# A change to a kernel

A Trainium2 kernel in raw Bass. Each change is traced through the code before it is run; then its result is given, and at the end why.

## The inputs

From the reference program:

~~~python
D_MODEL = 1024
BATCH = 1
SEQ = 256
DEPTH = 2
CHUNK = 64
N_MIXERS = 2
N_ATTN_LAYERS = (DEPTH + 1) // 2
N_REC_LAYERS = DEPTH // 2
N_HEADS = 16
HEAD_DIM = D_MODEL // N_HEADS
LEFT_CHUNKS = 8
BAND_CHUNKS = LEFT_CHUNKS + 1
BAND = BAND_CHUNKS * CHUNK
MAX_REL_DIST = 128
N_REL = 2 * MAX_REL_DIST + 1
NEG_INF = -1e30
D_RNN = D_MODEL
N_RG_BLOCKS = 8
RG_BLOCK = D_RNN // N_RG_BLOCKS
CONV_WIDTH = 4
RG_C = 8.0
D_FF = 4 * D_MODEL
RMS_EPS = 1e-6
DEPTH_2 = 1
HEAD_DIM_2 = 64
ATTN_WIDTH = D_MODEL // 2
N_ATTN_HEADS = ATTN_WIDTH // HEAD_DIM_2
N_KV_HEADS = 2
KV_WIDTH = N_KV_HEADS * HEAD_DIM_2
WINDOW = 128
BLOCK = 128
ROPE_THETA = 500000.0
ROTARY_DIM = HEAD_DIM_2 // 4
POOL_WINDOWS = (2, 4, 8, 16)
N_POOL_GROUPS = len(POOL_WINDOWS)
POOL_WIDTH = D_MODEL // 2
POOL_GROUP_WIDTH = POOL_WIDTH // N_POOL_GROUPS
MIX_WIDTH = ATTN_WIDTH + POOL_WIDTH
IN_WIDTH = ATTN_WIDTH + 2 * KV_WIDTH + POOL_WIDTH
D_FF_2 = 2816
EPS = 1e-6
_drawn_inputs = setup_inputs
def setup_inputs(seed=0):
    out = dict(first_inputs(seed))
    for name, value in second_inputs(seed + 1).items():
        if name != "x":
            out[name + "_2"] = value
    return out
def setup_inputs(seed=0):
    import zlib
    import numpy as np
    out = dict(_drawn_inputs(seed))
    spreads = {}
    factors = {'rec_b_ga': 28.226,
     'rec_b_gx': 8.0,
     'rec_b_o': 4.418,
     'sink_logits_2': 30.501,
     'ffn2_norm_2': 3.067}
    for name, (base, spread) in spreads.items():
        noise = np.random.default_rng([zlib.crc32(name.encode()), seed]).standard_normal(out[name].shape)
        drawn = base * np.exp(spread * noise) if base else spread * noise
        out[name] = jnp.asarray(drawn.astype(out[name].dtype))
    for name, factor in factors.items():
        out[name] = (out[name] * factor).astype(out[name].dtype)
    return out
~~~

## The kernel

This version passes the check below. Parts that the changes do not touch are left out, as marked.

~~~python
from dataclasses import dataclass, field
import numpy as np
import concourse.bass as bass
from concourse import mybir
F32 = mybir.dt.float32
F32R = mybir.dt.float32r
BF16 = mybir.dt.bfloat16
ACT = mybir.ActivationFunctionType
ALU = mybir.AluOpType
P = 128
S = 256
T = S // P
D = 1024
KB = D // P
EPS = 1e-6
HD = 64
QSCALE = HD ** -0.5
N_HEADS, CHUNK, MAX_REL = 16, 64, 128
CONV = 4
D_FF, D_FF_2 = 4096, 2816
# ... lines 21 to 26 stand in the diff
PIECE = 2048
RING = 3
RAW = 6
LOOK = RING - 1
# ... lines 31 to 34 left out
L0, M0, L1, M1, F1, X2, F2 = range(7)
# ... lines 36 to 52 left out
N_V, N_QK, N_WO = 0, 4, 12
FM0 = Ffn(M0, 16, 1, 16, 0)
N_REC, N_RO = 48, 56
FM1 = Ffn(M1, 60, 1, 16, 16)
FF1 = Ffn(F1, 92, 2, 11, 32)
N_MIX, N_OUT = 125, 130
FF2 = Ffn(F2, 134, 2, 11, 43)
TOTAL = 167
G_NU2 = 32
def bcast(ap, *dims):
    return bass.AP(tensor=ap.tensor, offset=ap.offset, ap=[list(ap.ap[0])] + [list(d) for d in dims])
def pair(ap):
    return ap.rearrange("p (b s) -> p b s", b=2)
def r32(ap):
    return ap.bitcast(F32)
def build(nc, A, out):
# ... lines 69 to 71 left out
    w_hi = [sb(f"w_hi{i}", [P, PIECE], F32R) for i in range(RING)]
    w_lo = [sb(f"w_lo{i}", [P, PIECE], F32R) for i in range(RING)]
    h = sb("h", [P, T, D])
    xT_hi, xT_lo = sb("xT_hi", [P, KB, S], F32R), sb("xT_lo", [P, KB, S], F32R)
    z_hi, z_lo = sb("z_hi", [P, 3, 2 * S], F32R), sb("z_lo", [P, 3, 2 * S], F32R)
    rms = sb("rms", [P, S])
    ident, ones = sb("ident", [P, P]), sb("ones", [P, S])
    zeros = sb("zeros", [P, P], BF16)
    diag = sb("diag", [P, T, P])
    rstd, rstd2, var = sb("rstd", [P, T]), sb("rstd2", [P, T]), sb("var", [P, T])
# ... lines 82 to 88 left out
    pool_w = sb("pool_w", [P, PG, P])
    tiny = sb("tiny", [P, 6, 4])
    sink = sb("sink", [P, HEADS_2])
    vbuf = sb("v", [P, T, D])
    work_bytes = 47 * 1024
    work = nc.alloc_sbuf_tensor("work", [P, work_bytes // 4], F32)
    bank = [nc.alloc_psum_tensor(f"bank{i}", [P, 512], F32)[:, :] for i in range(8)]
    acc = [[bank[0], bank[1]], [bank[2], bank[3]]]
    def at(kib, *shape):
        n, o = int(np.prod(shape)), int(kib * 256)
        assert (o + n) * 4 <= work_bytes, (kib, shape)
        v = work[:, o:o + n]
        if len(shape) == 1:
            return v
        names = "abcd"[:len(shape)]
        return v.rearrange(f"p ({' '.join(names)}) -> p {' '.join(names)}", **dict(zip(names, shape)))
# ... lines 105 to 107 left out
    def col(name, k):
        return cols[:, col_at[name] + k:col_at[name] + k + 1]
    def vec(name, i=0):
        return cols[:, col_at[name] + i * KB:col_at[name] + (i + 1) * KB]
    sem = nc.alloc_semaphore
    landed = [sem(f"landed{i}") for i in range(RAW)]
    hi_done, lo_done, used = sem("hi_done"), sem("lo_done"), sem("used")
# ... lines 115 to 123 stand in the diff
    acc_done, h_added, ss_done = sem("acc_done"), sem("h_added"), sem("ss_done")
    turned, xhi_done, xlo_done = sem("turned"), sem("xhi_done"), sem("xlo_done")
    ss_both, var_done, rstd_done, diag_done, spread_done, rms_done = (sem(n) for n in (
        "ss_both", "var_done", "rstd_done", "diag_done", "spread_done", "rms_done"))
    hn_done, hn_ss, hn_var, hn_rstd, rstd_both = (sem(n) for n in ("hn_done", "hn_ss", "hn_var", "hn_rstd", "rstd_both"))
    v_closed, last_closed = sem("v_closed"), sem("last_closed")
    z_t, z_f, zhi_done, zlo_done = sem("z_t"), sem("z_f"), sem("zhi_done"), sem("zlo_done")
    z_g, z_s = sem("z_g"), sem("z_s")
    sp_step, sp_exp, er_near, er_far, bias_done, v_done, qk_left = (sem(n) for n in (
        "sp_step", "sp_exp", "er_near", "er_far", "bias_done", "v_done", "qk_left"))
    oT_turned, mix_hi, mix_lo = sem("oT_turned"), sem("mix_hi"), sem("mix_lo")
    conv_pad, x_left, y_left, conv_first, conv_tap, gates_done, r_done, ig_done, nt_done, bx_done = (sem(n) for n in (
        "conv_pad", "x_left", "y_left", "conv_first", "conv_tap", "gates_done", "r_done", "ig_done", "nt_done",
        "bx_done"))
# ... lines 138 to 146 stand in the diff
        "last_h", "last_ss", "last_sum", "last_var", "last_root", "last_r", "last_hn", "last_left", "last_right"))
    def u_src(w, c):
        return w.rearrange("(k p) c -> p k c", p=P)[:, :, c:c + 2 * P]
    def d_src(w, r):
        return w[r:r + 2 * P, :].rearrange("(k p) c -> p k c", p=P)
    def ffn_pieces(ups, down, pairs):
        order = [u_src(w, 0) for w in ups]
        for p in range(1, pairs):
# ... lines 155 to 162 stand in the diff
    pieces += ffn_pieces([A["w1"][0]], A["w2"][0], FM0.pairs)
    pieces += [u_src(A["w_in"], m * 2 * P) for m in range(8)]
# ... lines 165 to 171 stand in the diff
    vec_rows = at(0, 2, P)
# ... lines 173 to 179 stand in the diff
    gains = [vec("norm_mix0"), vec("norm_mlp0"), vec("norm_mix1"), vec("norm_mlp1"), gg, vec("mix_norm"),
             vec("ffn2_norm")]
    acc_scale = [None, 1.0, 1.0, 1.0, 1.0, 0.5, 1.0]
    tmp = [at(0, 2 * S), at(2, 2 * S), at(4, 2 * S)]
    table, er = at(4, FAR + 1), at(5.5, ER)
    sp = [at(7 + i / 16, KB) for i in range(6)]
    qT, kT, bias = at(24, KB, S), at(32, KB, S), at(8, N_HEADS, S)
    er_dram = nc.dram_tensor("er_scratch", [N_HEADS, ER], F32, kind="Internal").ap()
    BP = S + CONV - 1
    xb, xc, rr, nt = at(4, KB, BP), at(13, KB, S), at(21, KB, S), at(29, KB, S)
# ... lines 190 to 199 stand in the diff
    mx, nm, sm, rc, sd, es = (tiny[:, i, :] for i in range(6))
    class Heads:
        def __init__(self, name, pairs, widths, q, k, v, masks, pt, pp, sinks):
            self.pairs, self.widths, self.q, self.k, self.v, self.masks = pairs, widths, q, k, v, masks
# ... lines 204 to 206 left out
            self.tiles = [(t, kt) for t in range(T) for kt in range(widths[t] // P)]
            self.qkhi, self.qklo, self.s, self.tm, self.nm, self.ex, self.tr, self.pt0, self.pt1, self.pv, self.rc, \
                self.oo = (sem(f"{name}_{k}") for k in ("qkhi", "qklo", "s", "tm", "nm", "ex", "tr", "pt0", "pt1",
# ... lines 210 to 215 stand in the diff
               [at(3, 384), at(4.5, 384)], [at(0, 384), at(1.5, 384)], False)
    a2 = Heads("a2", HEADS_2 // 2, [S, S], q2, k2, v2, lambda j, hd, t: mask2[:, t, :],
               [at(34, 2 * S), at(44, 2 * S)], [at(0, 2 * S), at(2, 2 * S)], True)
# ... lines 219 to 222 left out
    def two(ap):
        return bcast(ap, [0, 2], [1, S])
    def row_bcast(a, n):
        return bass.AP(tensor=a.tensor, offset=a.offset, ap=[[0, P], [1, n]])
    def sync(e):
        for t in range(T):
            e.dma_start(h[:, t, :], A["x"][t * P:(t + 1) * P, :]).then_inc(x_in[t], 16)
        for n, src in enumerate(pieces):
            if n >= RAW:
                e.wait_ge(lo_done, n - RAW + 1)
            dst = raw[n % RAW].rearrange("p (k c) -> p k c", k=src.shape[1])
            e.dma_start(dst, src).then_inc(landed[n % RAW], 16)
# ... lines 235 to 242 left out
    def scalar(e):
        def hi(n):
            e.wait_ge(landed[n % RAW], 16 * (n // RAW + 1))
            if n >= RING:
                e.wait_ge(used, n - RING + 1)
            e.activation(w_hi[n % RING], raw[n % RAW], ACT.Copy).then_inc(hi_done, 1)
# ... lines 249 to 260 left out
        def turn(j, later):
            for t in range(T):
                square(j, 0, t)
            for k in range(4):
                x_hi(j, k)
            hi(later)
            for t in range(T):
                square(j, 1, t)
            for k in range(4, KB):
                x_hi(j, k)
# ... lines 271 to 305 left out
        def split_qk(a, j):
            for x, xh in ((a.q, qk_home(j)[0][0]), (a.k, qk_home(j)[0][1])):
                if j >= 2:
                    e.wait_ge(a.s, 2 * j - 2)
                e.activation(xh, x[:, j, :], ACT.Copy).then_inc(a.qkhi, 1)
# ... lines 311 to 321 left out
        def copy_turned(a, j):
            n = len(a.tiles) * P
            e.wait_ge(a.tr, 2 * j + 2)
            if j:
                e.wait_ge(a.pv, j)
            e.activation(a.pt[1][:, 0:n], bank[7][:, 0:n], ACT.Copy).then_inc(a.pt1, 1)
        def heads_to_xT(slot, dst, k):
            e.wait_ge(oT_turned, k + 1)
            e.activation(xT_hi[:, 2 * slot:2 * slot + 2, :], pair(dst), ACT.Copy).then_inc(mix_hi, 1)
# ... lines 331 to 341 left out
        for half in range(2):
# ... lines 343 to 395 left out
        def mixed(p):
# ... lines 397 to 400 left out
            for n in (2 * p, 2 * p + 1):
# ... lines 402 to 404 left out
                else:
                    e.wait_ge(used, N_REC + 8)
                e.activation(xT_hi[:, n, :], xc[:, n, :], ACT.Copy).then_inc(mix_hi, 1)
# ... lines 408 to 413 left out
        for n in range(KB):
            e.activation(rr[:, n, :], rr[:, n, :], ACT.Exp, scale=spn[:, n:n + 1]).then_inc(a_done, 1)
# ... lines 416 to 423 left out
        for n in (N_RO + 2, N_RO + 3, N_RO + 4):
            hi(n)
        turn(M1, N_RO + 3 + LOOK)
        feed_forward(FM1)
# ... lines 428 to 469 stand in the diff
        feed_forward(FF2)
        for t in range(T):
            for half in range(2):
                i = 2 * t + half
# ... lines 474 to 480 left out
            e.activation(res[:, t, 0:HALF], hn[:, t, 0:HALF], ACT.Copy,
                         scale=rstd[:, t:t + 1]).then_inc(last_left, 1)
    def vector(e):
        def lo(n):
            e.wait_ge(hi_done, n + 1)
            e.tensor_tensor(w_lo[n % RING], raw[n % RAW], r32(w_hi[n % RING]), ALU.subtract).then_inc(lo_done, 1)
        def add(j, n_next, half, t):
            here = slice(half * HALF, (half + 1) * HALF)
            if (half, t) == (1, 1):
                e.wait_ge(used, n_next)
# ... lines 491 to 523 left out
        def spread(j):
            e.wait_ge(spread_done, j + 1)
            e.tensor_copy(rms, bank[7][:, 0:S]).then_inc(rms_done, 1)
# ... lines 527 to 596 left out
        def split_qk(a, j):
            (q_hi, k_hi), (q_lo, k_lo) = qk_home(j)
            for i, (x, xh, xl) in enumerate(((a.q, q_hi, q_lo), (a.k, k_hi, k_lo))):
                e.wait_ge(a.qkhi, 2 * j + i + 1)
                e.tensor_tensor(xl, x[:, j, :], r32(xh), ALU.subtract).then_inc(a.qklo, 1)
        def mask_and_max(a, j, hd):
# ... lines 603 to 611 left out
            if a.sinks:
                mine = sink[:, 2 * j + hd:2 * j + hd + 1]
# ... lines 614 to 618 left out
            if j:
                e.wait_ge(a.ex, 2 * j + hd - 1)
            e.tensor_scalar(nm[:, c], mx[:, c], -1.0, None, ALU.mult).then_inc(a.nm, 1)
        def recips(a, j):
            e.wait_ge(a.ex, 2 * j + 2)
            if a.sinks:
                e.wait_ge(a.es, j + 1)
                e.tensor_tensor(sm, sm, es, ALU.add).then_inc(a.sa, 1)
                e.wait_ge(a.sa, j + 1)
            if j:
                e.wait_ge(a.oo, j)
            e.reciprocal(rc, sm).then_inc(a.rc, 1)
        def copy_turned(a, j):
            n = len(a.tiles) * P
            e.wait_ge(a.tr, 2 * j + 1)
            if j:
                e.wait_ge(a.pv, j)
            e.tensor_copy(a.pt[0][:, 0:n], bank[7][:, 0:n]).then_inc(a.pt0, 1)
        def store_o(a, j):
            e.wait_ge(a.pv, j + 1)
            e.wait_ge(a.rc, j + 1)
# ... lines 640 to 646 stand in the diff
            e.wait_ge(mix_hi, k + 1)
            e.tensor_tensor(xT_lo[:, here, :], pair(dst), r32(xT_hi[:, here, :]), ALU.subtract).then_inc(mix_lo, 1)
        def sp0():
# ... lines 650 to 685 left out
        def beside(a, j, first_waits=()):
            if j:
                recips(a, j - 1)
                copy_turned(a, j - 1)
            for hd in range(2):
                mask_and_max(a, j, hd)
# ... lines 692 to 828 left out
        turn(F1, FF1.n0)
        feed_forward(FF1)
        turn(X2, N_MIX)
        def mix_leave(m, dst, scale=1.0):
# ... lines 833 to 919 stand in the diff
        for t in range(T):
            for half in range(2):
                if (t, half) == (1, 1):
                    e.wait_ge(used, TOTAL)
                else:
                    e.wait_ge(last_closed, 2 * t + half if t else 1)
                here = slice(half * HALF, (half + 1) * HALF)
                e.scalar_tensor_tensor(out=h[:, t, here], in0=acc[t][half], scalar=0.5, in1=h[:, t, here],
                                       op0=ALU.mult, op1=ALU.add).then_inc(last_h, 1)
                e.wait_ge(last_h, 2 * t + half + 1)
# ... lines 930 to 935 left out
            e.tensor_tensor(v, ssq[:, 2 * t:2 * t + 1], ssq[:, 2 * t + 1:2 * t + 2], ALU.add).then_inc(last_sum, 1)
            e.wait_ge(last_sum, t + 1)
            e.tensor_scalar(v, v, 1.0 / D, EPS, ALU.mult, ALU.add).then_inc(last_var, 1)
            e.wait_ge(last_root, t + 1)
            e.reciprocal(rstd[:, t:t + 1], root[:, t:t + 1]).then_inc(last_r, 1)
# ... lines 941 to 943 left out
    def gpsimd(e):
        def rstds(j):
            e.wait_ge(var_done, j + 1)
            e.tensor_tensor(rstd, var, minus_half, ALU.pow).then_inc(rstd_done, 1)
# ... lines 948 to 999 left out
        e.wait_ge(ss_done, 4 * L1 + 4)
        for t in range(T):
            e.tensor_tensor(h[:, t, :], h[:, t, :], bo, ALU.add).then_inc(h_bo, 1)
        rstds(M1)
        e.dma_start(nf, row_bcast(A["norm_final"], D)).then_inc(in_norm_final, 16)
# ... lines 1005 to 1032 stand in the diff
        def split(n):
            e.wait_ge(hi_done, n + 1)
            e.wait_ge(lo_done, n + 1)
        def u_block(n, k, dst):
            whi = w_hi[n % RING].rearrange("p (k c) -> p k c", k=KB)
            wlo = w_lo[n % RING].rearrange("p (k c) -> p k c", k=KB)
            for b in range(2):
                o, cut = dst[:, b * S:(b + 1) * S], slice(b * P, (b + 1) * P)
                e.matmul(o, whi[:, k, cut], xT_hi[:, k, :], start=(k == 0 and b == 0), stop=False,
                         skip_group_check=True)
                e.matmul(o, whi[:, k, cut], xT_lo[:, k, :], start=False, stop=False, skip_group_check=True)
                last = e.matmul(o, wlo[:, k, cut], xT_hi[:, k, :], start=False, stop=(k == KB - 1),
                                skip_group_check=True)
            return last
        def u_piece(n, dst, between=None):
            split(n)
            for k in range(KB):
                mm = u_block(n, k, dst)
                if k == KB - 1:
                    mm.then_inc(used, 1)
                if between and k in between:
                    between[k]()
        def d_part(n, lhs, t, kks, halves, first=False, last=False):
            whi = w_hi[n % RING].rearrange("p (k c) -> p k c", k=2)
            wlo = w_lo[n % RING].rearrange("p (k c) -> p k c", k=2)
            for kk in kks:
                xhi, xlo = lhs(kk, t)
                for x, ws in ((xhi, (whi, wlo)), (xlo, (whi,))):
                    for w in ws:
                        for half in halves:
                            mm = e.matmul(acc[t][half], x, w[:, kk, half * 512:(half + 1) * 512],
                                          start=(first and kk == 0 and x is xhi and w is whi),
                                          stop=(last and kk == 1 and x is xlo), skip_group_check=True)
            return mm
        def d_piece(n, lhs, first=False):
            split(n)
            d_part(n, lhs, 0, (0, 1), (0, 1), first)
            d_part(n, lhs, 1, (0, 1), (0, 1), first).then_inc(used, 1)
        def from_xT(i):
            return lambda kk, t: (xT_hi[:, 2 * i + kk, t * P:(t + 1) * P], xT_lo[:, 2 * i + kk, t * P:(t + 1) * P])
        def from_z(s):
            return lambda kk, t: (z_hi[:, s, kk * S + t * P:kk * S + (t + 1) * P],
                                  z_lo[:, s, kk * S + t * P:kk * S + (t + 1) * P])
        def turn(j, k):
            for t in range(T):
                if j:
                    e.wait_ge(h_added, 4 * (j - 1) + 2 * (k // 4) + t + 1)
                else:
                    e.wait_ge(x_in[t], 16)
                if t == 0 and k >= 4:
# ... lines 1083 to 1097 stand in the diff
            d_part(n1, lhs1, 1, (0, 1), (0, 1)).then_inc(used, 1)
            d_part(n2, lhs2, 1, (0, 1), (0,), last=True).then_inc(closed, 1)
            d_part(n2, lhs2, 1, (0, 1), (1,), last=True).then_inc(used, 1)
        def first_u_piece(j, n, dst):
            split(n)
            for k in range(KB):
                e.wait_ge(xlo_done, KB * j + k + 1)
                mm = u_block(n, k, dst)
# ... lines 1106 to 1108 left out
            mm.then_inc(used, 1)
        def spread(j):
            for t in range(T):
                e.wait_ge(diag_done, 2 * j + t + 1)
                sp_ = e.matmul(bank[7][:, t * P:(t + 1) * P], ones[:, 0:P], diag[:, t, :], start=True, stop=True)
            sp_.then_inc(spread_done, 1)
        def feed_forward(f, j_next):
# ... lines 1116 to 1138 left out
            one, two = ((f.down(x), from_z(x % f.bufs)) for x in (p - 1, p))
            z_ready(p - 1)
            split(one[0])
            if j_next is None:
                d_part(*one, 0, (0, 1), (0, 1))
                z_ready(p)
                split(two[0])
                d_part(*two, 0, (0, 1), (0, 1), last=True).then_inc(last_closed, 1)
                closing_tokens(one, two, last_closed)
            else:
# ... lines 1149 to 1155 stand in the diff
            for hd in range(2):
                r = slice(hd * HD, (hd + 1) * HD)
                if j:
                    e.wait_ge(a.tm, 4 * j + 2 * hd - 2)
                for t in range(T):
                    dst, w, tok = bank[4 + hd][:, a.cut(t)], a.widths[t], slice(t * P, (t + 1) * P)
                    e.matmul(dst, q_hi[r, tok], k_hi[r, 0:w], start=True, stop=False)
                    e.matmul(dst, q_hi[r, tok], k_lo[r, 0:w], start=False, stop=False)
                    mm = e.matmul(dst, q_lo[r, tok], k_hi[r, 0:w], start=False, stop=True)
                mm.then_inc(a.s, 1)
        def turn_weights(a, j, hd):
            e.wait_ge(a.ex, 2 * j + hd + 1)
            if hd:
                e.wait_ge(a.pt0, j + 1)
            elif j:
                e.wait_ge(a.pt1, j)
            for i, (t, kt) in enumerate(a.tiles):
                o = a.off[t] + kt * P
                tr = e.transpose(bank[7][:, i * P:(i + 1) * P], a.pp[hd][:, o:o + P], ident)
            tr.then_inc(a.tr, 1)
        def apply_weights(a, j):
            e.wait_ge(a.pt0, j + 1)
            e.wait_ge(a.pt1, j + 1)
            if j:
                e.wait_ge(a.oo, j)
            for hd in range(2):
# ... lines 1182 to 1190 stand in the diff
            for i in range(4):
                tr = e.transpose(dst[:, i * P:(i + 1) * P], a.o[:, 2 * m + i // 2, i % 2, :], ident)
            tr.then_inc(oT_turned, 1)
# ... lines 1194 to 1205 left out
        one, two = (N_V + 2, from_xT(2)), (N_V + 3, from_xT(3))
# ... lines 1207 to 1210 left out
        d_part(*two, 0, (0, 1), (0, 1), last=True).then_inc(v_closed, 1)
        closing_tokens(one, two, v_closed)
        spread(L0)
        def qk_piece(m, steps=()):
            n, dst = N_QK + m, bank[1 + m % 3]
# ... lines 1216 to 1253 left out
        e.wait_ge(mix_lo, 2)
        d_part(N_WO, from_xT(0), 1, (0, 1), (0, 1), True).then_inc(used, 1)
# ... lines 1256 to 1262 left out
        d_part(N_WO + 1, from_xT(1), 1, (0, 1), (0, 1)).then_inc(used, 1)
        e.wait_ge(mix_lo, 3)
        apply_weights(a1, 6)
        one, two = (N_WO + 2, from_xT(2)), (N_WO + 3, from_xT(3))
        split(N_WO + 2)
        d_part(*one, 0, (0, 1), (0,))
        turn_weights(a1, 7, 0)
        turn_weights(a1, 7, 1)
        d_part(*one, 1, (0, 1), (0,))
        apply_weights(a1, 7)
# ... lines 1273 to 1279 stand in the diff
            e.wait_ge(conv_tap, 3 * n + 3)
            if n >= 4:
                e.wait_ge(ig_done, n - 3)
            e.matmul(dst[:, 0:S], gate_w[:, 0, n, :], xc[:, n, :], start=True, stop=True)
            e.matmul(dst[:, S:2 * S], gate_w[:, 1, n, :], xc[:, n, :], start=True, stop=True).then_inc(gates_done, 1)
# ... lines 1285 to 1288 left out
        for m in range(2, 6):
            n, dst = N_REC + m, bank[[6, 4, 5, 6][m - 2]]
# ... lines 1291 to 1293 left out
            for k in range(KB):
                mm = u_block(n, k, dst)
                if k == KB - 1:
                    mm.then_inc(used, 1)
# ... lines 1298 to 1305 left out
        for k in range(KB):
            u_block(N_REC + 7, k, bank[4]).then_inc(xT_read if k < KB - 1 else used, 1)
        for i in range(2):
            e.wait_ge(mix_lo, 4 + 2 * i + 2)
            d_piece(N_RO + i, from_xT(i), first=(i == 0))
        one, two = (N_RO + 2, from_xT(2)), (N_RO + 3, from_xT(3))
        e.wait_ge(mix_lo, 4 + 6)
        split(N_RO + 2)
# ... lines 1314 to 1396 stand in the diff
        def _(e):
            sync(e)
        @block.scalar
# ... lines 1400 to 1410 left out
def shape_constants():
# ... lines 1412 to 1415 left out
    rope = np.zeros((P, 2, S), f)
# ... lines 1417 to 1424 left out
    mats = np.zeros((P, 5, P), f)
    for a in range(2):
        s = slice(a * HD, (a + 1) * HD)
        mats[s, 0, s] = rot
        for g in range(KV_2):
            mats[g * HD:(g + 1) * HD, 1 + 2 * g, s] = np.eye(HD, dtype=f)
            mats[g * HD:(g + 1) * HD, 2 + 2 * g, s] = rot
    qpos = np.arange(T)[None, :, None] * P + np.arange(P)[:, None, None]
# ... lines 1433 to 1444 stand in the diff
    def flat(name, *shape):
        return np.ascontiguousarray(inputs[name]).reshape(shape)
    nm, nl = inputs["norm_mix"], inputs["norm_mlp"]
# ... lines 1448 to 1468 left out
    A = {k: nc.dram_tensor(f"in_{k}", a.shape, F32, kind="ExternalInput").ap() for k, a in arrays.items()}
# ... lines 1470 to 1473 left out
~~~

## The check

Each version is built for the chip and then run in the instruction-level simulator with its race detector on. The run must end, and the outputs must be finite and agree with the reference within bounds. A version can fail by a data race, a semaphore race, a deadlock, NaN or inf, wrong values, a read of memory that it has not written, or a refusal by the build. The simulator fills memory that was never written with NaN and refuses most reads of bytes that still belong to an earlier tile. The race detector takes semaphore waits and drains, with what follows from them, as order. Queue order serves between TensorE's matmuls and transposes, except in the row-tile case below; on another engine it does not order a compute instruction's write after an earlier compute instruction's read, whatever the distance. It also counts as data races, when nothing orders them, two engines on one PSUM bank and 32-partition quadrant, reads included; two matmuls from different row tiles of one tiling mode into one bank and quadrant; and two Pool instructions in which different Q7 cores both read or both write the same 16 partitions, the cores being counted from each operand's start partition. A wait on an engine's compute instruction covers its earlier compute instructions. Most reads of SBUF or PSUM bytes last written under another tensor's name are refused, padding included.

## Change 1, to the kernel above

~~~diff
--- before.py
+++ after.py
@@ -21,6 +21,7 @@
 HEADS_2, KV_2, WINDOW, ROT, THETA = 8, 2, 128, 16, 500000.0
 POOL_WINDOWS = (2, 4, 8, 16)
 PG = len(POOL_WINDOWS)
+BAND0 = P - max(POOL_WINDOWS) // 2
 NEG = -1e30
 ER, FAR = 384, 2 * MAX_REL
 TERMS = 9
@@ -115,9 +116,9 @@
     x_in = [sem(f"x_in{t}") for t in range(T)]
     vec_in = [sem(f"vec_in{g}") for g in range(2)]
     in_rel, in_bias, in_gate_a, in_gate_x, in_pool_w, in_sink, in_b_o, in_norm_final, in_norm_last, \
-        in_rope, in_mats, in_mask2, in_inv = (sem(f"in_{n}") for n in (
+        in_rope, in_mats, in_mask2, in_pool_m = (sem(f"in_{n}") for n in (
             "rel", "bias", "gate_a", "gate_x", "pool_w", "sink", "b_o", "norm_final", "norm_last", "rope", "mats",
-            "mask2", "inv"))
+            "mask2", "pool_m"))
     er_out, out_done = sem("er_out"), sem("out_done")
     consts = sem("consts")
     vec_turned, cols_done = sem("vec_turned"), sem("cols_done")
@@ -138,9 +139,8 @@
     a_done, sq_done, m_done, mult_done, b_dve, b_pool, hs_done, y_done, o_done, xT_read, h_bo = (sem(n) for n in (
         "a_done", "sq_done", "m_done", "mult_done", "b_dve", "b_pool", "hs_done", "y_done", "o_done", "xT_read",
         "h_bo"))
-    mix_left, csum_zero, cs_scan, cs_tail, d_done, e_done, mean_done, pool_done, k_rot, v_turned, v2_done = (
-        sem(n) for n in ("mix_left", "csum_zero", "cs_scan", "cs_tail", "d_done", "e_done", "mean_done", "pool_done",
-                         "k_rot", "v_turned", "v2_done"))
+    mix_left, pc_closed, pc_left, pool_d, d_left, k_rot, v_turned, v2_done = (sem(n) for n in (
+        "mix_left", "pc_closed", "pc_left", "pool_d", "d_left", "k_rot", "v_turned", "v2_done"))
     kc_done, k2_done, qcos_done, q_rot, qsin_done, q2_done, pool_y = (sem(n) for n in (
         "kc_done", "k2_done", "qcos_done", "q_rot", "qsin_done", "q2_done", "pool_y"))
     last_h, last_ss, last_sum, last_var, last_root, last_r, last_hn, last_left, last_right = (sem(n) for n in (
@@ -155,8 +155,9 @@
             order += [u_src(w, p * 2 * P) for w in ups]
             order.append(d_src(down, (p - 1) * 2 * P))
         return order + [d_src(down, (pairs - 1) * 2 * P)]
-    MIX_COL = [512, 0, 768, 256, 1024]
-    OUT_ROW = [2, 0, 3, 1]
+    def pool_src(i):
+        return A["w_in2"][i * 4 * P:(i + 1) * 4 * P, 768:1280].rearrange("(k p) c -> p k c", p=P)
+    OUT_ROW = [2, 3, 0, 1]
     pieces = [d_src(A["w_qkv"][:, 2 * D:3 * D], i * 2 * P) for i in range(4)]
     pieces += [u_src(A["w_qkv"], m % 2 * D + m // 2 * 2 * P) for m in range(8)]
     pieces += [d_src(A["w_o"], i * 2 * P) for i in range(4)]
@@ -165,7 +166,7 @@
     pieces += [d_src(A["rec_w_o"], i * 2 * P) for i in range(4)]
     pieces += ffn_pieces([A["w1"][1]], A["w2"][1], FM1.pairs)
     pieces += ffn_pieces([A["f1_gate"], A["f1_up"]], A["f1_down"], FF1.pairs)
-    pieces += [u_src(A["w_in2"], c) for c in MIX_COL]
+    pieces += [u_src(A["w_in2"], 512), u_src(A["w_in2"], 0), pool_src(0), pool_src(1), u_src(A["w_in2"], 256)]
     pieces += [d_src(A["w_out"], i * 2 * P) for i in OUT_ROW]
     pieces += ffn_pieces([A["f2_gate"], A["f2_up"]], A["f2_down"], FF2.pairs)
     assert len(pieces) == TOTAL
@@ -173,7 +174,7 @@
     VEC_ROWS = [P, ncols - P]
     junk = at(0, 2 * T, HALF)
     turn_banks = [[bank[i] for i in {L0: (5, 6, 7, 4), X2: (6, 7, 4, 5)}.get(j, (6, 7, 0, 2))] for j in range(7)]
-    MIX_BANK = [0, 2, 3, 1, 2]
+    MIX_BANK = {0: 0, 1: 2, 4: 0}
     a_ = vec("a_param")
     spp, spn, gg = extra[:, 0:KB], extra[:, KB:2 * KB], extra[:, 2 * KB:3 * KB]
     conv_bias = extra[:, 3 * KB:]
@@ -190,10 +191,12 @@
     ig, sq = [at(37 + i, S) for i in range(2)], [at(39 + i, S) for i in range(2)]
     bo = at(41, D)
     nf = at(8, D)
-    q2, k2, v2 = at(24, 4, S), at(28, 4, S), vbuf.rearrange("p t (a b) -> p t a b", a=2)[:, :, 0, :]
+    q2, k2, v2 = at(24, 4, S), at(28, 4, S), vbuf[:, :, 0:P]
     cs_t, mats, mask2 = at(18, 2, S), at(20, 5, P), at(32, T, S)
-    pc, csums, dd = at(4, PG, S), [at(8, S + 17), at(22.5, S + 17)], [at(i, S) for i in (10, 11, 12, 13)]
-    inv, kv = at(36, PG, 2, S), at(12, 2 * S)
+    pcT, dT, pool_m = at(4, T, 4 * P), at(8, PG, S), at(36, T, PG, S)
+    kv = at(12, 2 * S)
+    pc_bank, d_bank, y_bank = [bank[1], bank[3]], [bank[1], bank[3]], [bank[2], bank[1]]
+    k_bank, rot_bank = [bank[4], bank[0]], [bank[6], bank[5]]
     qf, tq = at(14, 2 * S), at(16, 2 * S)
     cos, sin = cs_t[:, 0, :], cs_t[:, 1, :]
     res, hn = at(16, T, D), at(24, T, D)
@@ -210,6 +213,11 @@
                                                        "pv", "rc", "o"))
             if sinks:
                 self.sd, self.es, self.sa = (sem(f"{name}_{k}") for k in ("sd", "es", "sa"))
+        def values(self, j, hd):
+            if self.sinks:
+                g = (2 * j + hd) // (HEADS_2 // KV_2)
+                return slice(g * HD, (g + 1) * HD), 0
+            return slice(j * P, (j + 1) * P), hd * HD
         def cut(self, t):
             return slice(self.off[t], self.off[t] + self.widths[t])
     a1 = Heads("a1", KB, [P, S], qT, kT, vbuf, lambda j, hd, t: bias[:, 2 * j + hd, 0:[P, S][t]][:, ::-1],
@@ -428,42 +436,54 @@
         turn(F1, FF1.n0 - 1 + LOOK)
         feed_forward(FF1)
         turn(X2, N_MIX - 1 + LOOK)
-        hi(N_MIX + LOOK)
+        def pc_leave(t):
+            if t == 0:
+                e.wait_ge(pc_closed, 1)
+            else:
+                e.wait_ge(used, N_MIX + 4)
+            e.activation(pcT[:, t, :], pc_bank[t], ACT.Copy, scale=rstd[:, t:t + 1]).then_inc(pc_left, 1)
+        def d_leave(p):
+            e.wait_ge(pool_d, p + 1)
+            e.activation(dT[:, 2 * p:2 * p + 2, :], pair(d_bank[p]), ACT.Copy).then_inc(d_left, 1)
+        def pool_split(p, homes):
+            e.wait_ge(pool_y, 2 * p + 2)
+            if p:
+                e.wait_ge(used, N_MIX + 5)
+            for i in range(2):
+                e.activation(homes[i], y_bank[p][:, i * S:(i + 1) * S], ACT.Copy,
+                             scale=col("pool_scale", 2 * p + i)).then_inc(mix_hi, 1)
+        hi(N_MIX + 2)
+        hi(N_MIX + 3)
         e.wait_ge(v_turned, 2)
         for t in range(T):
-            for g in range(KV_2):
-                e.activation(v2[:, t, g * 4 * HD:(g + 1) * 4 * HD].rearrange("p (r d) -> p r d", d=HD),
-                             bcast(bank[7][:, t * P + g * HD:t * P + (g + 1) * HD], [0, 4], [1, HD]),
-                             ACT.Copy).then_inc(v2_done, 1)
-        hi(N_MIX + 1 + LOOK)
-        hi(N_MIX + 2 + LOOK)
+            e.activation(v2[:, t, :], bank[7][:, t * P:(t + 1) * P], ACT.Copy).then_inc(v2_done, 1)
+        hi(N_MIX + 4)
         e.wait_ge(q2_done, 1)
         split_qk(a2, 0)
         split_qk(a2, 1)
-        hi(N_MIX + 3 + LOOK)
+        hi(N_OUT)
         exps(a2, 0)
-        hi(N_MIX + 4 + LOOK)
+        e.wait_ge(rstd_done, X2 + 1)
+        pc_leave(0)
+        pc_leave(1)
         copy_turned(a2, 0)
         exps(a2, 1)
-        def pool_split(p):
-            e.wait_ge(pool_y, 2 * p + 2)
-            e.wait_ge(used, N_MIX + 5)
-            for g in (2 * p, 2 * p + 1):
-                src = bank[3 if p == 0 else 5][:, (g % 2) * S:(g % 2 + 1) * S]
-                e.activation(xT_hi[:, g + 2 * p, :], src, ACT.Copy, scale=col("pool_scale", g)).then_inc(mix_hi, 1)
-        pool_split(0)
+        hi(N_OUT + 1)
+        d_leave(0)
+        d_leave(1)
+        pool_split(0, [z_hi[:, 2, i * S:(i + 1) * S] for i in range(2)])
+        pool_split(1, [xT_hi[:, 2 + i, :] for i in range(2)])
+        copy_turned(a2, 1)
+        hi(N_OUT + 2)
         e.wait_ge(q2_done, 2)
         split_qk(a2, 2)
         split_qk(a2, 3)
-        hi(N_OUT + LOOK)
-        copy_turned(a2, 1)
+        heads_to_xT(2, bank[6], 4)
         exps(a2, 2)
-        heads_to_xT(1, bank[6], 4)
-        hi(N_OUT + 1 + LOOK)
+        hi(N_OUT + 3)
         copy_turned(a2, 2)
         exps(a2, 3)
-        pool_split(1)
-        hi(N_OUT + 2 + LOOK)
+        hi(FF2.n0)
         copy_turned(a2, 3)
         heads_to_xT(3, bank[4], 5)
         turn(F2, N_OUT + 3 + LOOK)
@@ -640,7 +660,7 @@
             e.wait_ge(a.qklo, 2 * j + 2)
             e.tensor_tensor(a.o[:, j, :, :].rearrange("p t (h d) -> p h t d", h=2),
                             bass.AP(tensor=bank[6].tensor, offset=bank[6].offset,
-                                    ap=[list(bank[6].ap[0]), [2 * P + HD, 2], [P, 2], [1, HD]]),
+                                    ap=[list(bank[6].ap[0]), [2 * P + a.values(j, 1)[1], 2], [P, 2], [1, HD]]),
                             bcast(rc, [2, 2], [1, 2], [0, HD]), ALU.mult).then_inc(a.oo, 1)
         def heads_to_xT(slot, dst, k):
             here = slice(2 * slot, 2 * slot + 2)
@@ -833,87 +853,80 @@
             e.wait_ge(used, N_MIX + m + 1)
             e.scalar_tensor_tensor(out=dst, in0=pair(bank[MIX_BANK[m]]), scalar=scale, in1=rms_pair(), op0=ALU.mult,
                                    op1=ALU.mult).then_inc(mix_left, 1)
-        def sums(g):
-            csum = csums[g % 2]
-            e.wait_ge(mix_left, 3 + g // 2 * 2)
-            if g < 2:
-                e.wait_ge(csum_zero, g + 1)
-            else:
-                e.wait_ge(d_done, 2 * (g - 2) + 2)
-            e.tensor_tensor_scan(csum[:, 9:9 + S], ones, pc[:, g, :], 0.0, ALU.mult, ALU.add).then_inc(cs_scan, 1)
-            e.wait_ge(cs_scan, g + 1)
-            e.tensor_copy(csum[:, 9 + S:17 + S], bcast(csum[:, 8 + S:9 + S], [0, 8])).then_inc(cs_tail, 1)
         def rope_q(i):
-            e.wait_ge(mix_left, 2 + 2 * i)
+            e.wait_ge(mix_left, 2 + i)
             e.tensor_tensor(q2[:, 2 * i:2 * i + 2, :], pair(qf), two(cos), ALU.mult).then_inc(qcos_done, 1)
             e.wait_ge(q_rot, i + 1)
-            e.tensor_tensor(pair(tq), pair(bank[0]), two(sin), ALU.mult).then_inc(qsin_done, 1)
+            e.wait_ge(k2_done, i + 1)
+            e.tensor_tensor(pair(tq), pair(rot_bank[i]), two(sin), ALU.mult).then_inc(qsin_done, 1)
             e.wait_ge(qcos_done, i + 1)
             e.wait_ge(qsin_done, i + 1)
             e.tensor_tensor(q2[:, 2 * i:2 * i + 2, :], q2[:, 2 * i:2 * i + 2, :], pair(tq),
                             ALU.add).then_inc(q2_done, 1)
-        def pool_split(p, first_hi):
-            e.wait_ge(mix_hi, first_hi + 2)
-            for g in (2 * p, 2 * p + 1):
-                src = bank[3 if p == 0 else 5][:, (g % 2) * S:(g % 2 + 1) * S]
-                e.scalar_tensor_tensor(out=xT_lo[:, g + 2 * p, :], in0=src, scalar=col("pool_scale", g),
-                                       in1=r32(xT_hi[:, g + 2 * p, :]), op0=ALU.mult,
+        def rope_k(g):
+            e.wait_ge(k_rot, g + 1)
+            if g:
+                e.wait_ge(q2_done, 1)
+            e.tensor_tensor(tq[:, 0:S], k_bank[g][:, 0:S], cos, ALU.mult).then_inc(kc_done, 1)
+            e.tensor_tensor(tq[:, S:2 * S], k_bank[g][:, S:2 * S], sin, ALU.mult).then_inc(kc_done, 1)
+            e.wait_ge(kc_done, 2 * g + 2)
+            e.tensor_tensor(k2[:, 2 * g:2 * g + 2, :], two(tq[:, 0:S]), two(tq[:, S:2 * S]),
+                            ALU.add).then_inc(k2_done, 1)
+        def pool_split(p, homes, highs):
+            for i in range(2):
+                e.wait_ge(mix_hi, 12 + 2 * p + i + 1)
+                e.scalar_tensor_tensor(out=homes[i], in0=y_bank[p][:, i * S:(i + 1) * S],
+                                       scalar=col("pool_scale", 2 * p + i), in1=r32(highs[i]), op0=ALU.mult,
                                        op1=ALU.subtract).then_inc(mix_lo, 1)
-        lo(N_MIX + LOOK)
+        def masks(j):
+            for hd in range(2):
+                mask_and_max(a2, j, hd)
+        lo(N_MIX + 2)
         spread(X2)
         e.wait_ge(rms_done, X2 + 1)
         e.wait_ge(ss_done, 4 * X2 + 4)
         mix_leave(0, pair(kv))
+        lo(N_MIX + 3)
         e.wait_ge(in_rope, 16)
-        for g in range(KV_2):
-            e.wait_ge(k_rot, g + 1)
-            if g:
-                e.wait_ge(k2_done, g)
-            e.tensor_tensor(tq[:, 0:S], bank[4 + g][:, 0:S], cos, ALU.mult).then_inc(kc_done, 1)
-            e.tensor_tensor(tq[:, S:2 * S], bank[4 + g][:, S:2 * S], sin, ALU.mult).then_inc(kc_done, 1)
-            e.wait_ge(kc_done, 2 * g + 2)
-            e.tensor_tensor(k2[:, 2 * g:2 * g + 2, :], two(tq[:, 0:S]), two(tq[:, S:2 * S]),
-                            ALU.add).then_inc(k2_done, 1)
-        lo(N_MIX + 1 + LOOK)
+        rope_k(0)
         mix_leave(1, pair(qf), QSCALE)
         rope_q(0)
-        lo(N_MIX + 2 + LOOK)
-        mix_leave(2, pc[:, 0:2, :])
-        sums(0)
-        sums(1)
-        e.wait_ge(v2_done, 4)
+        split_qk(a2, 0)
+        lo(N_MIX + 4)
         e.wait_ge(in_mask2, 16)
         e.wait_ge(in_sink, 16)
-        split_qk(a2, 0)
-        beside(a2, 0)
+        masks(0)
         split_qk(a2, 1)
-        lo(N_MIX + 3 + LOOK)
-        e.wait_ge(q2_done, 1)
-        e.wait_ge(qsin_done, 1)
-        mix_leave(3, pair(qf), QSCALE)
-        beside(a2, 1)
+        rope_k(1)
+        recips(a2, 0)
+        copy_turned(a2, 0)
+        masks(1)
+        store_o(a2, 0)
+        lo(N_OUT)
+        lo(N_OUT + 1)
+        recips(a2, 1)
+        copy_turned(a2, 1)
+        pool_split(0, *([zz[:, 2, i * S:(i + 1) * S] for i in range(2)] for zz in (z_lo, z_hi)))
+        e.wait_ge(q_rot, 1)
+        mix_leave(4, pair(qf), QSCALE)
+        pool_split(1, *([xx[:, 2 + i, :] for i in range(2)] for xx in (xT_lo, xT_hi)))
         rope_q(1)
-        pool_split(0, 12)
-        store_o(a2, 0)
-        mix_leave(4, pc[:, 2:4, :])
-        sums(2)
-        sums(3)
         split_qk(a2, 2)
-        beside(a2, 2)
+        store_o(a2, 1)
         split_qk(a2, 3)
-        lo(N_MIX + 4 + LOOK)
-        lo(N_OUT + LOOK)
-        store_o(a2, 1)
-        heads_to_xT(1, bank[6], 14)
-        beside(a2, 3)
-        lo(N_OUT + 1 + LOOK)
+        lo(N_OUT + 2)
+        masks(2)
+        heads_to_xT(2, bank[6], 16)
+        recips(a2, 2)
+        copy_turned(a2, 2)
+        masks(3)
         store_o(a2, 2)
-        pool_split(1, 15)
-        lo(N_OUT + 2 + LOOK)
         recips(a2, 3)
         copy_turned(a2, 3)
+        lo(N_OUT + 3)
         store_o(a2, 3)
         heads_to_xT(3, bank[4], 17)
+        lo(FF2.n0)
         turn(F2, FF2.n0)
         feed_forward(FF2)
         e.wait_ge(in_norm_last, 16)
@@ -1005,28 +1018,11 @@
         rstds(F1)
         e.wait_ge(hn_var, 1)
         e.tensor_tensor(rstd2, var, minus_half, ALU.pow).then_inc(hn_rstd, 1)
-        rstds(X2)
         e.dma_start(cs_t, A["rope"]).then_inc(in_rope, 16)
         e.dma_start(mats, A["mats"]).then_inc(in_mats, 16)
         e.dma_start(mask2, A["mask2"]).then_inc(in_mask2, 16)
-        e.dma_start(inv.rearrange("p g w s -> p (g w s)"), row_bcast(A["inv"], PG * 2 * S)).then_inc(in_inv, 16)
-        e.wait_ge(ss_done, 4 * X2 + 4)
-        for i in range(2):
-            e.memset(csums[i][:, 0:9], 0.0).then_inc(csum_zero, 1)
-        e.wait_ge(v_turned, 2)
-        e.wait_ge(in_inv, 16)
-        for g in range(PG):
-            half, csum, d = POOL_WINDOWS[g] // 2, csums[g % 2], dd[2 * (g % 2):2 * (g % 2) + 2]
-            e.wait_ge(cs_tail, g + 1)
-            for i in range(2):
-                lo_, hi_ = 8 - half + i, 8 + half + i
-                e.tensor_tensor(d[i], csum[:, hi_:hi_ + S], csum[:, lo_:lo_ + S], ALU.subtract).then_inc(d_done, 1)
-                e.wait_ge(d_done, 2 * g + i + 1)
-                e.tensor_tensor(d[i], d[i], inv[:, g, i, :], ALU.mult).then_inc(e_done, 1)
-            e.wait_ge(e_done, 2 * g + 2)
-            e.tensor_tensor(d[0], d[0], d[1], ALU.add).then_inc(mean_done, 1)
-            e.wait_ge(mean_done, g + 1)
-            e.tensor_tensor(pc[:, g, :], d[0], pc[:, g, :], ALU.subtract).then_inc(pool_done, 1)
+        e.dma_start(pool_m, A["pool_m"]).then_inc(in_pool_m, 16)
+        rstds(X2)
         rstds(F2)
         e.dma_start(nf, row_bcast(A["norm_last"], D)).then_inc(in_norm_last, 16)
     def tensor(e):
@@ -1083,15 +1079,19 @@
                     e.wait_ge(xlo_done, KB * j + k - 3)
                 tr = e.transpose(turn_banks[j][k % 4][:, t * P:(t + 1) * P], h[:, t, k * P:(k + 1) * P], ident)
             tr.then_inc(turned, 1)
-        def closing(one, two, j):
-            (n1, lhs1), (n2, lhs2) = one, two
+        def closing(two, j, rest=None):
+            n2, lhs2 = two
             split(n2)
             for t in range(T):
                 d_part(n2, lhs2, t, (0, 1), (0,), last=True).then_inc(acc_done, 1)
-            d_part(n1, lhs1, 1, (0, 1), (1,)).then_inc(used, 1)
-            for k in range(4):
-                turn(j, k)
+            if rest:
+                rest()
+                for k in range(4):
+                    turn(j, k)
             d_part(n2, lhs2, 0, (0, 1), (1,), last=True).then_inc(acc_done, 1)
+            if not rest:
+                for k in range(4):
+                    turn(j, k)
             d_part(n2, lhs2, 1, (0, 1), (1,), last=True).then_inc(used, 1)
         def closing_tokens(one, two, closed):
             (n1, lhs1), (n2, lhs2) = one, two
@@ -1149,7 +1149,7 @@
                 for t, half in ((0, 0), (1, 0), (0, 1)):
                     d_part(*one, t, (0, 1), (half,))
                 z_ready(p)
-                closing(one, two, j_next)
+                closing(two, j_next, lambda: d_part(*one, 1, (0, 1), (1,)).then_inc(used, 1))
         def scores(a, j):
             (q_hi, k_hi), (q_lo, k_lo) = qk_home(j)
             e.wait_ge(a.qklo, 2 * j + 2)
@@ -1182,9 +1182,10 @@
                 for t in range(T):
                     mine = [(i, kt) for i, (tt, kt) in enumerate(a.tiles) if tt == t]
                     for m, (i, kt) in enumerate(mine):
-                        mm = e.matmul(bank[6][:, (2 * hd + t) * P:(2 * hd + t + 1) * P],
-                                      a.pt[hd][:, i * P:(i + 1) * P], a.v[:, kt, j * P:(j + 1) * P],
-                                      start=(m == 0), stop=(m == len(mine) - 1))
+                        cols_ = a.values(j, hd)[0]
+                        o = (2 * hd + t) * P
+                        mm = e.matmul(bank[6][:, o:o + cols_.stop - cols_.start], a.pt[hd][:, i * P:(i + 1) * P],
+                                      a.v[:, kt, cols_], start=(m == 0), stop=(m == len(mine) - 1))
             mm.then_inc(a.pv, 1)
         def heads_to_xT(a, m, dst):
             e.wait_ge(a.oo, 2 * m + 2)
@@ -1273,7 +1274,7 @@
         d_part(*one, 0, (0, 1), (1,))
         heads_to_xT(a1, 3, bank[4])
         e.wait_ge(mix_lo, 4)
-        closing(one, two, M0)
+        closing(two, M0, lambda: d_part(*one, 1, (0, 1), (1,)).then_inc(used, 1))
         feed_forward(FM0, L1)
         def gates(n):
             dst = bank[n % 4]
@@ -1314,83 +1315,107 @@
         for t, half in ((0, 0), (1, 0), (0, 1)):
             d_part(*one, t, (0, 1), (half,))
         e.wait_ge(mix_lo, 4 + 8)
-        closing(one, two, M1)
+        closing(two, M1, lambda: d_part(*one, 1, (0, 1), (1,)).then_inc(used, 1))
         feed_forward(FM1, F1)
         feed_forward(FF1, X2)
-        def mix_piece(m, between):
-            if m >= 3:
-                e.wait_ge(mix_left, m - 2)
-            u_piece(N_MIX + m, bank[MIX_BANK[m]], between)
+        def pc_part(i, t, kks):
+            n = N_MIX + 2 + i
+            whi = w_hi[n % RING].rearrange("p (k c) -> p k c", k=4)
+            wlo = w_lo[n % RING].rearrange("p (k c) -> p k c", k=4)
+            tok = slice(t * P, (t + 1) * P)
+            for kk in kks:
+                k = 4 * i + kk
+                e.matmul(pc_bank[t], xT_hi[:, k, tok], whi[:, kk, :], start=(k == 0), stop=False, skip_group_check=True)
+                e.matmul(pc_bank[t], xT_hi[:, k, tok], wlo[:, kk, :], start=False, stop=False, skip_group_check=True)
+                mm = e.matmul(pc_bank[t], xT_lo[:, k, tok], whi[:, kk, :], start=False, stop=(k == KB - 1),
+                              skip_group_check=True)
+            return mm
         def turn_kv():
             e.wait_ge(mix_left, 1)
             e.wait_ge(in_mats, 16)
             for g in range(KV_2):
-                e.matmul(bank[4 + g][:, 0:S], mats[:, 1 + 2 * g, :], kv[:, 0:S], start=True, stop=True)
-                e.matmul(bank[4 + g][:, S:2 * S], mats[:, 2 + 2 * g, :], kv[:, 0:S], start=True,
+                e.matmul(k_bank[g][:, 0:S], mats[:, 1 + 2 * g, :], kv[:, 0:S], start=True, stop=True)
+                e.matmul(k_bank[g][:, S:2 * S], mats[:, 2 + 2 * g, :], kv[:, 0:S], start=True,
                          stop=True).then_inc(k_rot, 1)
             e.wait_ge(rms_done, X2 + 1)
             for t in range(T):
                 e.transpose(bank[7][:, t * P:(t + 1) * P], kv[:, S + t * P:S + (t + 1) * P], ident).then_inc(
                     v_turned, 1)
         def rot_q(i):
-            e.wait_ge(mix_left, 2 + 2 * i)
-            e.wait_ge(k2_done, 2)
+            e.wait_ge(mix_left, 2 + i)
             if i:
-                e.wait_ge(qsin_done, 1)
-            e.matmul(bank[0], mats[:, 0, :], qf, start=True, stop=True).then_inc(q_rot, 1)
-        def pool_products(p, dst):
+                e.wait_ge(a2.tm, 8)
+            e.matmul(rot_bank[i], mats[:, 0, :], qf, start=True, stop=True).then_inc(q_rot, 1)
+        def pool_means(p):
+            e.wait_ge(in_pool_m, 16)
+            e.wait_ge(pc_left, 2)
+            for i in range(2):
+                g = 2 * p + i
+                e.matmul(d_bank[p][:, i * S:(i + 1) * S], pcT[:, 0, g * P:(g + 1) * P], pool_m[:, 0, g, :], start=True,
+                         stop=False, skip_group_check=True)
+                mm = e.matmul(d_bank[p][:, i * S + BAND0:(i + 1) * S], pcT[:, 1, g * P:(g + 1) * P],
+                              pool_m[:, 1, g, BAND0:], start=False, stop=True, skip_group_check=True)
+            mm.then_inc(pool_d, 1)
+        def pool_products(p):
             e.wait_ge(in_pool_w, 16)
-            for g in (2 * p, 2 * p + 1):
-                e.wait_ge(pool_done, g + 1)
-                e.matmul(dst[:, (g % 2) * S:(g % 2 + 1) * S], pool_w[:, g, :], pc[:, g, :], start=True,
+            e.wait_ge(d_left, p + 1)
+            for i in range(2):
+                e.matmul(y_bank[p][:, i * S:(i + 1) * S], pool_w[:, 2 * p + i, :], dT[:, 2 * p + i, :], start=True,
                          stop=True).then_inc(pool_y, 1)
         first_u_piece(X2, N_MIX, bank[MIX_BANK[0]])
-        mix_piece(1, {2: lambda: spread(X2), 6: turn_kv})
-        mix_piece(2, {4: lambda: rot_q(0)})
-        mix_piece(3, {4: lambda: scores(a2, 0)})
-        def late_products():
-            rot_q(1)
-            e.wait_ge(v2_done, 4)
-            apply_weights(a2, 0)
-            e.wait_ge(mix_left, 3)
-            pool_products(0, bank[3])
-        e.wait_ge(v2_done, 4)
-        mix_piece(4, {0: lambda: turn_weights(a2, 0, 0), 3: lambda: scores(a2, 1),
-                      4: lambda: turn_weights(a2, 0, 1), 6: late_products})
-        turn_weights(a2, 1, 0)
+        u_piece(N_MIX + 1, bank[MIX_BANK[1]], {2: lambda: spread(X2), 6: turn_kv})
+        split(N_MIX + 2)
+        pc_part(0, 0, (0, 1))
+        rot_q(0)
+        pc_part(0, 0, (2, 3))
+        pc_part(0, 1, range(4)).then_inc(used, 1)
+        scores(a2, 0)
+        split(N_MIX + 3)
+        pc_part(1, 0, range(4)).then_inc(pc_closed, 1)
+        pc_part(1, 1, (0, 1))
+        e.wait_ge(v2_done, 2)
+        turn_weights(a2, 0, 0)
+        pc_part(1, 1, (2, 3)).then_inc(used, 1)
+        turn_weights(a2, 0, 1)
+        scores(a2, 1)
+        e.wait_ge(k2_done, 2)
+        u_piece(N_MIX + 4, bank[MIX_BANK[4]], {
+            1: lambda: apply_weights(a2, 0), 3: lambda: pool_means(0), 4: lambda: pool_means(1),
+            5: lambda: turn_weights(a2, 1, 0), 6: lambda: pool_products(0), 7: lambda: pool_products(1)})
+        turn_weights(a2, 1, 1)
         e.wait_ge(mix_lo, 14)
-        e.wait_ge(mix_left, 5)
-        e.wait_ge(qsin_done, 2)
-        out_n = N_OUT
-        split(out_n)
-        d_part(out_n, from_xT(0), 0, (0, 1), (0, 1), True)
+        e.wait_ge(mix_left, 3)
+        e.wait_ge(d_left, 2)
+        split(N_OUT)
+        d_part(N_OUT, from_z(2), 0, (0, 1), (0,), True)
+        rot_q(1)
+        d_part(N_OUT, from_z(2), 1, (0, 1), (0,), True)
+        apply_weights(a2, 1)
+        d_part(N_OUT, from_z(2), 1, (0, 1), (1,), True)
+        e.wait_ge(mix_lo, 16)
+        d_part(N_OUT, from_z(2), 0, (0, 1), (1,), True).then_inc(used, 1)
         scores(a2, 2)
-        turn_weights(a2, 1, 1)
-        d_part(out_n, from_xT(0), 1, (0, 1), (0, 1), True).then_inc(used, 1)
-        apply_weights(a2, 1)
         heads_to_xT(a2, 0, bank[6])
+        split(N_OUT + 1)
+        d_part(N_OUT + 1, from_xT(1), 0, (0, 1), (0, 1))
         turn_weights(a2, 2, 0)
-        e.wait_ge(mix_lo, 15)
-        split(out_n + 1)
-        d_part(out_n + 1, from_xT(1), 0, (0, 1), (0, 1))
         scores(a2, 3)
         turn_weights(a2, 2, 1)
-        d_part(out_n + 1, from_xT(1), 1, (0, 1), (0, 1)).then_inc(used, 1)
+        d_part(N_OUT + 1, from_xT(1), 1, (0, 1), (0, 1)).then_inc(used, 1)
+        e.wait_ge(mix_lo, 17)
         apply_weights(a2, 2)
-        e.wait_ge(a2.tm, 16)
-        pool_products(1, bank[5])
-        one, two = (out_n + 2, from_xT(2)), (out_n + 3, from_xT(3))
-        e.wait_ge(mix_lo, 17)
-        split(out_n + 2)
+        one, two = (N_OUT + 2, from_xT(2)), (N_OUT + 3, from_xT(3))
+        split(N_OUT + 2)
         d_part(*one, 0, (0, 1), (0,))
         turn_weights(a2, 3, 0)
+        d_part(*one, 1, (0, 1), (0,))
         turn_weights(a2, 3, 1)
-        d_part(*one, 1, (0, 1), (0,))
+        d_part(*one, 0, (0, 1), (1,))
         apply_weights(a2, 3)
-        d_part(*one, 0, (0, 1), (1,))
+        d_part(*one, 1, (0, 1), (1,)).then_inc(used, 1)
         heads_to_xT(a2, 1, bank[4])
         e.wait_ge(mix_lo, 18)
-        closing(one, two, F2)
+        closing(two, F2)
         feed_forward(FF2, None)
     with nc.Block() as block:
         @block.sync
@@ -1433,12 +1458,15 @@
     kpos = np.arange(S)[None, None, :]
     mask = np.where(np.abs(qpos - kpos) <= WINDOW, 0.0, NEG).astype(f)
     t = np.arange(S)
-    inv = np.zeros((PG, 2, S), f)
+    pool_m = np.zeros((PG, S, S), f)
+    s = np.arange(S)[:, None]
     for g, w in enumerate(POOL_WINDOWS):
         for i in range(2):
             lo, hi = np.clip(t - w // 2 + i, 0, S), np.clip(t + w // 2 + i, 0, S)
-            inv[g, i] = 0.5 / (hi - lo)
-    return {"rope": rope, "mats": mats, "mask2": mask, "inv": inv}
+            pool_m[g] += np.where((s >= lo) & (s < hi), 0.5 / (hi - lo), 0.0).astype(f)
+        pool_m[g] -= np.eye(S, dtype=f)
+    pool_m = np.ascontiguousarray(pool_m.reshape(PG, T, P, S).transpose(2, 1, 0, 3))
+    return {"rope": rope, "mats": mats, "mask2": mask, "pool_m": pool_m}
 def kernel(**inputs):
     import concourse.bacc as bacc
     from concourse.bass_utils import run_bass_kernel_spmd
~~~

### Trace

1. Hunks in order.
 - `BAND0 = P - 8 = 120`.
 - Semaphores: the scan set goes; `pc_closed, pc_left, pool_d, d_left` and `in_pool_m` come.
 - Pieces: `pool_src(i)` loads four row blocks by 512 columns, and `OUT_ROW` becomes 2,3,0,1.
 - Buffers: `v2` is `vbuf[:, :, 0:P]`; `pcT` at 4, `dT` at 8, `pool_m` at 36 KiB; new bank lists.
 - `values` gives each head's V columns and offset.
 - Scalar: `pc_leave`, `d_leave`, `pool_split`, new order.
 - Vector: `store_o` stride, `rope_k`, `pool_split`, new order.
 - Pool: scans go, one DMA comes, and `rstds(X2)` moves after the DMAs.
 - Tensor: `closing`, `pc_part`, `pool_means`, `pool_products`, mixer order.
 - Constants: `pool_m` replaces `inv`.

2. Space. `pcT` is 1024 floats, 4–8 KiB. `dT` is 8–12, then `kv` 12–14, `qf` 14–16, `tq` 16–18, `cs_t` 18–20, `mats` 20–22.5, `q2` and `k2` 24–32, `mask2` 32–34, `pp` 34–36 and 44–46. `pool_m` is 2*4*256 = 2048 floats, 36–44 KiB, ending at byte 45056 of 48128. No live ranges overlap. `pt` is 0–4.

3. Do the earlier DMAs overwrite something live? They now follow the `hn_var` wait instead of `rstds(X2)`. The layer-1 buffers `xc`, `rr`, `nt`, `ig`, `sq`, `bo` reach into 18–44 KiB. Vector increments `hn_var` after the M1 feed-forward, whose input already depends on those buffers' results and on `h_bo`. The printed F1 buffers, `tmp` 0–6 and `nf` 8–12, lie elsewhere. Nothing printed conflicts.

4. Constant. `pool_m` goes (PG,S,S) to (P,T,PG,S), matching the tile. Source tokens from 128 up reach target t if t + w/2 + 1 > 128; with w=16 that is t ≥ 120, which equals `BAND0`. In `pool_means` the first matmul of each half starts a group over 256 columns, and the second adds to columns 120–255. The second half's start clears bits after the first half has finished, so no sum is lost.

5. `pc_part`. Bank 1 (t=0) and bank 3 (t=1) were `acc[0][1]` and `acc[1][1]`; `turn(X2, k>=4)` waited `h_added` for them. `start` comes at k=0 only. `used` gets one increment each for N_MIX, +1, `pc_part(0,1)`, `pc_part(1,1,(2,3))` and the fifth piece, so `wait_ge(used, N_MIX + 4)` in `pc_leave(1)` means bank 3 is closed. `pc_closed` covers bank 1. The scale reads `rstd` after `rstd_done` X2+1, which also follows the squares that used `junk` 0–8.

6. K and Q. `k_bank[1]` is bank 0, written after `mix_left` 1, when `kv` has left it. The fifth piece goes back into bank 0 after `wait_ge(k2_done, 2)`. `tq` is shared: `rope_q(0)` waits `k2_done` 1, `rope_k(1)` waits `q2_done` 1, `rope_q(1)` waits `k2_done` 2. Rotation 0 in bank 6 is read before Vector's `pt0` copy, so `apply_weights(a2, 0)` is ordered after it. Rotation 1 in bank 5 waits `a2.tm` 8, the end of `masks(1)`.

7. Heads. For j=0, `values` gives columns 0:64 and for j=2, 64:128; the transposed V holds group g at g*64. `store_o` steps 2P+0 between heads, where the results start at (2*hd+t)*P. For a1 the step is 2P+64 as before. The addresses agree.

8. Does the order close into a cycle? Scalar `hi(N_MIX+3)` needs used N_MIX+1; `hi(N_MIX+4)` needs N_MIX+2; `hi(N_OUT)` needs N_MIX+3, given before `scores(a2, 0)`; `hi(N_OUT+1)` needs N_MIX+4. `turn_weights(a2,0,1)` needs `pt0` 1, which Vector reaches after `rope_k(1)`. At k=5, `ex` 3 follows `masks(1)`. At k=6, `d_left` 1 follows `exps(a2, 1)` and `hi(N_OUT+1)`. After the piece, `turn_weights(1,1)` needs `pt0` 2, which Vector makes before its `pool_split(0)`. No cycle up to here.

9. `pool_products(0)` fills bank 2 with two 256-column halves and increments `pool_y` for each. Bank 2's old owner, q piece 1, was read before `mix_left` 2. Scalar waits `pool_y` 2 and then runs two activations, for i=0 reading `y_bank[0][:, 0:S]` and for i=1 reading `y_bank[0][:, S:2 * S]`, each followed by `.then_inc(mix_hi, 1)`. PE is out of the bank by then.

10. Who else reads bank 2 then? Vector's `pool_split(0, ...)` waits `e.wait_ge(mix_hi, 12 + 2 * p + i + 1)` inside the loop. The base is 12: four `mix_hi` in L0 and eight in L1, and the removed call with `first_hi` 12 agrees. For p=0, i=0 the wait is 13, met by Scalar's first activation alone. Vector then reads bank 2 columns 0–255, all 128 partitions, while Scalar's second activation reads bank 2 columns 256–511.

11. Does another wait separate the two? The removed Vector code waited `first_hi + 2` once, so both Scalar reads had ended before its first read. In the new code the instructions in front of the Vector read are `recips(a2, 1)` and `copy_turned(a2, 1)`. They rest on `ex` 4 and on `tr` 3, given at k=5, earlier than `pool_y`. Scalar's second activation has no wait in the loop for p=0 and none on `mix_lo`. So nothing orders that pair in either direction. The Trainium skill on PSUM says that ScalarE reading with VectorE on one bank and quadrant collides, even at disjoint columns; the check counts it too.

12. For p=1 the same happens in bank 1: waits of 15 and 16 against Scalar's increments to 15 and 16. The intervening `mix_leave(4)` waits only `used`, so it gives no order with Scalar's i=1 read there.

13. Remaining places. N_OUT into bank 0 waits `mix_left` 3; bank 2 waits `mix_lo` 14; bank 3 waits `d_left` 2; bank 1 waits `mix_lo` 16. `xT_hi[2:4]` is overwritten after `used` N_MIX+5. `z` slot 2 is read by `from_z(2)`; `qk_home` is not printed, so its slots are not judged. `closing(two, F2)` without `rest` follows an explicit `used` increment for `one`, so its count holds.

14. Weighing. Addresses, values and waits elsewhere hold in the printed lines. The unordered Scalar and Vector reads of bank 2, then bank 1, follow directly from the per-half wait and stand on every run as a missing order. The forecast is a PSUM bank conflict reported by the race detector, first in `pool_split(0)`.

Verdict before the run: it fails with a data race (chance of passing: 6 in 100).

### Result

The version failed with a data race.

~~~text
PsumBankConflict: PSUM bank conflict (core 0): DVE READ(bank2) and the earlier Activation READ(bank2) both use PSUM bank 2, partitions 0-31, and nothing orders them: the earlier instruction is Activation instruction #407 and engine DVE is only synchronized with Activation instructions through #406.
Prior Instruction I-1350 : ACT Activation out=[dt.float32r@z_hi_set+1280:[[1536, 128], [1, 256]]] in=[dt.float32@bank2_set+256:[[512, 128], [1, 256]], 0, dt.float32@cols_set+145:[[148, 128], [1, 1]], 0] func=ActivationFunctionType.Copy  update:S[mix_hi]++1
Current Instruction I-3005 : DVE TensorScalarPtr wait:S[mix_hi]>=13 out=[dt.float32r@z_lo_set+1024:[[1536, 128], [1, 256]]] in=[dt.float32@bank2_set:[[512, 128], [1, 256]], dt.float32@cols_set+144:[[148, 128], [1, 1]], dt.float32@z_hi_set+1024:[[1536, 128], [1, 256]]] op0=AluOpType.mult reverse0=False op1=AluOpType.subtract reverse1=False apply_transpose=False is_tensor_scalar_addr=False is_scalar_tensor_tensor=True is_tensor_tensor_scan=False negate_second_output=False  update:S[mix_lo]++1
~~~

## Trying a fix

Steps 10 to 12 found this fault. Activation #407 is Scalar's second read, bank2+256; DVE's read of bank2 waits `mix_hi` 13, which covers only #406. A repair must hold Vector until both Scalar reads of each `pool_split` end, in bank 1 too.

~~~diff
--- before.py
+++ after.py
@@ -874,6 +874,6 @@
                             ALU.add).then_inc(k2_done, 1)
         def pool_split(p, homes, highs):
+            e.wait_ge(mix_hi, 12 + 2 * p + 2)
             for i in range(2):
-                e.wait_ge(mix_hi, 12 + 2 * p + i + 1)
                 e.scalar_tensor_tensor(out=homes[i], in0=y_bank[p][:, i * S:(i + 1) * S],
                                        scalar=col("pool_scale", 2 * p + i), in1=r32(highs[i]), op0=ALU.mult,
~~~

Vector now waits for `mix_hi` 14 before bank 2 and 16 before bank 1, so both Scalar reads precede its first. Scalar's second activation needs nothing from Vector after the first, so no cycle appears; increments and space are unchanged. The later `mix_hi` 17 and `mix_lo` counts still agree. What remains is a fault hidden behind this one, in left-out lines such as `qk_home` or the order of the output piece. A pass is likely. Chance of passing: 87 in 100.

The patched version passed the check.

The pass confirms that one wait per `pool_split`, for 14 and then 16, closes both bank pairs and hides no further fault that the check finds; the patched version was not run on a chip. The patch cures the fault and keeps the rest of the change. It gives up Vector working on one half while Scalar copies the other. The try's "must" is too strong: by the printed lines, Scalar's second read could instead have waited for `mix_lo` 13, and for 15 in bank 1. The forecast's doubt about `qk_home` rests on left-out lines.

## Why change 1 failed

The rule is that two engines may not use one PSUM bank and quadrant at the same time, reads included, even at disjoint columns. The stated check counts it, and the Trainium skill on PSUM measured it for ScalarE and VectorE reads, with an error status and, mostly, wrong data for the readers. A chip run in which the two reads overlap would be harmed. Before the change, one wait for `first_hi + 2` covered both reads.

The trace in hindsight. The forecast was right, and steps 10 and 11 decided it. Two slips stand in it. Step 1 says "Pool: scans go", but `e.tensor_tensor_scan(csum[:, 9:9 + S]` stood in Vector's `sums`; Pool lost its memsets and the subtract, multiply and add loop. Step 2 swaps two names: `Heads` takes `pt` before `pp`, so for `a2` `pt` lies at 34–36 and 44–46 KiB and `pp` at 0–4 KiB; the ranges themselves are right. Step 3 rests on left-out lines for where `hn_var` is incremented. Step 12's gap in bank 1 was never reported by a run, since the first run stopped at bank 2 and the patched version waits for 16 there. That version's pass also settles, for the simulator, the `z` slot 2 homes that step 13 left unjudged.

To carry over. When a wait is split per half so that one engine can follow another through a PSUM bank, check what the first engine still reads or writes there: two engines using different columns of one bank and quadrant need an order too, even when both only read.
